# A change to a kernel

A Trainium2 kernel in Tile. Each change is traced through the code before it is run; then its result is given, and at the end why.

## The inputs

From the reference program:

~~~python
D_MODEL = 2048
BATCH = 1
SEQ = 256
DEPTH = 2
DEC_BATCH = 8
DEC_SEQ = 8
PAST_LEN = 1024
PAGE_SIZE = 128
N_META = 16
N_MIXERS = 2
N_HGRN_LAYERS = (DEPTH + 1) // 2
N_SWA_LAYERS = DEPTH // 2
HGRN_EXPAND = 128
HGRN_WIDTH = D_MODEL
HGRN_HEADS = HGRN_WIDTH // HGRN_EXPAND
HGRN_DK = HGRN_EXPAND
HGRN_DV = HGRN_WIDTH // HGRN_HEADS
HGRN_CHUNK = 64
SWA_HEAD_DIM = 64
SWA_Q_HEADS = D_MODEL // SWA_HEAD_DIM
SWA_KV_HEADS = SWA_Q_HEADS // 8
SWA_GROUP = SWA_Q_HEADS // SWA_KV_HEADS
SWA_WIDTH = SWA_Q_HEADS * SWA_HEAD_DIM
SWA_KV_WIDTH = SWA_KV_HEADS * SWA_HEAD_DIM
SWA_SCALE = SWA_HEAD_DIM ** -0.5
WINDOW = 128
SWA_BLOCK = 128
DEEPNORM_ALPHA = (2.0 * DEPTH) ** 0.25
DEEPNORM_BETA = (8.0 * DEPTH) ** -0.25
LN_EPS = 1e-5
RMS_EPS = 1e-6
kernel_name = 'hybrid_hgrn2_swa_sink_deepnorm_step'
_drawn_inputs = setup_inputs
def setup_inputs(seed: int = 0) -> dict:
    key = jax.random.key(seed)
    ks = jax.random.split(key, 16)
    nrm = jax.random.normal
    f32 = jnp.float32
    swa_in_width = 2 * SWA_WIDTH + 2 * SWA_KV_WIDTH
    return {
        'x_prompt': nrm(ks[0], (BATCH, SEQ, D_MODEL), f32),
        'x_sample': nrm(ks[1], (DEC_BATCH, DEC_SEQ, D_MODEL), f32),
        'state_hgrn': 0.5 * nrm(ks[2], (N_HGRN_LAYERS, DEC_BATCH, HGRN_HEADS, HGRN_DK, HGRN_DV), f32),
        'cache_swa_k': nrm(ks[3], (N_SWA_LAYERS, DEC_BATCH, WINDOW, SWA_KV_HEADS, SWA_HEAD_DIM), f32),
        'cache_swa_v': nrm(ks[4], (N_SWA_LAYERS, DEC_BATCH, WINDOW, SWA_KV_HEADS, SWA_HEAD_DIM), f32),
        'meta_tokens': nrm(ks[5], (N_META, D_MODEL), f32),
        'hgrn_w_in': nrm(ks[6], (N_HGRN_LAYERS, D_MODEL, 4 * HGRN_WIDTH), f32) * D_MODEL ** -0.5,
        'hgrn_lb_logits': 0.1 * nrm(ks[7], (DEPTH + 1, HGRN_WIDTH), f32),
        'hgrn_norm_w': 1.0 + 0.02 * nrm(ks[8], (N_HGRN_LAYERS, HGRN_HEADS, HGRN_DV), f32),
        'hgrn_w_out': nrm(ks[9], (N_HGRN_LAYERS, HGRN_WIDTH, D_MODEL), f32) * (HGRN_WIDTH ** -0.5 * DEEPNORM_BETA),
        'swa_w_in': nrm(ks[10], (N_SWA_LAYERS, D_MODEL, swa_in_width), f32) * D_MODEL ** -0.5,
        'swa_sinks': 0.5 * nrm(ks[11], (N_SWA_LAYERS, SWA_Q_HEADS), f32),
        'swa_w_out': nrm(ks[12], (N_SWA_LAYERS, SWA_WIDTH, D_MODEL), f32) * (SWA_WIDTH ** -0.5 * DEEPNORM_BETA),
        'ln_g': 1.0 + 0.02 * nrm(ks[13], (DEPTH, D_MODEL), f32),
        'ln_b': 0.02 * nrm(ks[14], (DEPTH, D_MODEL), f32),
    }
def setup_inputs(seed=0):
    import zlib
    import numpy as np
    out = dict(_drawn_inputs(seed))
    spreads = {}
    factors = {}
    for name, (base, spread) in spreads.items():
        noise = np.random.default_rng([zlib.crc32(name.encode()), seed]).standard_normal(out[name].shape)
        drawn = base * np.exp(spread * noise) if base else spread * noise
        out[name] = __import__('jax').numpy.asarray(drawn.astype(out[name].dtype))
    for name, factor in factors.items():
        out[name] = (out[name] * factor).astype(out[name].dtype)
    return out
~~~

## The kernel

This version passes the check below. Parts that the changes do not touch are left out, as marked.

~~~python
import math
from contextlib import ExitStack
import numpy as np
import concourse.bass as bass
import concourse.tile as tile
from concourse import mybir
from concourse.masks import make_identity
F32 = mybir.dt.float32
F32R = mybir.dt.float32r
U8 = mybir.dt.uint8
AF = mybir.ActivationFunctionType
ALU = mybir.AluOpType
AX = mybir.AxisListType
PSUM = bass.MemoryType.PSUM
P = 128
D = 2048
KT = D // P
# ... lines 18 to 22 left out
TY = T - TM
# ... lines 24 to 27 left out
KC = 4
NKC = KT // KC
BIG = 1e30
def level_masks():
# ... lines 32 to 66 left out
                            else:
                                ok = s // 8 == c // 8
                    m[p, 480 + blk * 128 + j * 32 + c] = ok
# ... lines 70 to 77 stand in the diff
    dist = (i + 16) - a
    f[:, 8:152] = np.where((dist >= 0) & (dist < 128), 0.0, -BIG)
    b = np.arange(256)[None, :]
# ... lines 81 to 85 left out
    for q in range(2):
        kb, kt = np.divmod(np.arange(64)[None, :], 8)
        f[:, 536 + 64 * q:600 + 64 * q] = np.where((kb == 4 * q + i // 32) & (kt <= t), 0.0, -BIG)
    return f
class Stream:
# ... lines 91 to 100 left out
    def add(self, tiles, kouter=False, last_first=True):
# ... lines 102 to 110 left out
    def spawn(self, g):
        self.side.append([self.tick, g])
    def raw(self, n, eng=None):
        e = self.e
        while self.nr < min(n, len(self.cseq)):
            t, kc = self.cseq[self.nr]
            rk = t.get("rk", 2)
            if kc % rk == 0:
                r = t.get("pool", e.wraw).tile([P, rk * KC, P], F32, tag="raw", name=f"raw_{t['name']}_{kc}")
                src = t["w"][kc * KC * P:(kc + rk) * KC * P, t["col"]:t["col"] + P].rearrange("(k p) c -> p k c", p=P)
# ... lines 121 to 124 left out
    def conv_hi(self, n):
        e = self.e
        while self.nh < min(n, len(self.cseq)):
            t, kc = self.cseq[self.nh]
            self.raw(self.nh + 1)
            hi = e.wcv.tile([P, KC, P], F32R, tag="whi", name=f"whi_{t['name']}_{kc}")
# ... lines 131 to 133 left out
    def conv(self, n):
        e = self.e
        while self.nc < min(n, len(self.cseq)):
            t, kc = self.cseq[self.nc]
            self.conv_hi(self.nc + 1)
            lo = e.wcv.tile([P, KC, P], F32R, tag="wlo", name=f"wlo_{t['name']}_{kc}")
            hi = t.pop(("hi", kc))
            e.nc.vector.tensor_tensor(lo, t.pop(("raw", kc)), hi.bitcast(F32), op=ALU.subtract)
# ... lines 142 to 157 left out
    def run(self):
        e = self.e
        nc = e.nc
        while self.i < len(self.seq):
# ... lines 162 to 166 left out
            if "ps" not in t:
                bank, tag = t.get("bank", (e.pj, "pj"))
# ... lines 169 to 174 left out
            hi, lo = t.pop(("hl", kc))
            for kk in range(KC):
# ... lines 177 to 180 left out
                first, last = t["done"] == 1, t["done"] == KT
# ... lines 182 to 192 left out
def hybrid_trunk(tc, x_prompt, x_sample, state_hgrn, cache_k, cache_v, meta, w_in0, lb_logits, norm_w, w_out0,
# ... lines 194 to 200 left out
    with es:
        es.enter_context(tc.manual_schedule())
        pool = lambda name, bufs=1, **kw: es.enter_context(tc.tile_pool(name=name, bufs=bufs, **kw))
        cp = pool("const")
# ... lines 205 to 213 stand in the diff
            return mm.tile([P, 512], F32, tag="mm", name=name)
        xh = [xp.tile([P, TX], F32R, tag=f"xh{k}", name=f"xh{k}") for k in range(KT)]
# ... lines 216 to 222 stand in the diff
        nc.vector.memset(mhalf, -0.5)
        st = Stream(e)
        def split(hi, lo, src):
            nc.scalar.copy(hi, src)
            nc.vector.tensor_tensor(lo, src, hi.bitcast(F32), op=ALU.subtract)
# ... lines 228 to 234 left out
        hp1 = hes.enter_context(tc.tile_pool(name="hg1", bufs=1))
        hp = hes.enter_context(tc.tile_pool(name="hg2", bufs=2))
# ... lines 237 to 239 left out
        def tile_of(name, col, w, hi, lo, epi, t0=0, n=T):
            return {"name": name, "col": col, "w": w, "xh": hi, "xl": lo, "epi": epi, "t0": t0, "n": n}
        xc = {}
        def load_x(c0, n):
            t = xin.tile([P, 3, n * P], F32, tag=f"xin{c0}", name=f"xin{c0}")
            cs = slice(c0 * P, (c0 + n) * P)
# ... lines 246 to 250 left out
        def trans_x(k):
            t = xc[k]
            ps = pm(f"xT{k}")
            nc.tensor.transpose(ps[:, 80:208], t[:, 0, :], ident)
            nc.tensor.transpose(ps[:, 208:336], t[:, 1, :], ident)
            nc.tensor.transpose(ps[:, 0:80], t[0:80, 2, :], ident[0:80, 0:80])
            nc.scalar.copy(xh[k][:, 0:NP], ps[:, NS:T])
            nc.scalar.copy(xh[k][:, NP:T], ps[:, 0:NS])
            nc.vector.tensor_tensor(xl[k][:, 0:NP], ps[:, NS:T], xh[k][:, 0:NP].bitcast(F32), op=ALU.subtract)
            nc.vector.tensor_tensor(xl[k][:, NP:T], ps[:, 0:NS], xh[k][:, NP:T].bitcast(F32), op=ALU.subtract)
# ... lines 261 to 267 stand in the diff
            nc.tensor.matmul(pw[:, 0:128], ones, ones, start=True, stop=True)
        ready = {}
        hd = {}
        one = {}
        for nm, w in (("f", 384), ("qp", 448), ("iT", 384), ("at", 3 * 132), ("a32", 96), ("sq0", 256),
                      ("sq1", 256), ("qi0", 177), ("qi1", 177), ("w64", 64)):
            one[nm] = hp1.tile([P, w], F32, tag=nm, name=nm)
            nc.gpsimd.memset(one[nm], 1.0 if nm == "w64" else 0.0)
        kx, qx = [], []
        for q in range(1, 4):
# ... lines 278 to 299 stand in the diff
        e3 = ct("e3", [P, 48])
        mx = ct("mx", [P, H])
        nw = tv[:, 48:64]
        lng = [tv[:, 64:80], tv[:, 80:96]]
        lnb = [tv[:, 96:112], tv[:, 112:128]]
        def prologue():
            trans_x(3)
            yield 8
            for k in range(KC, KT):
                trans_x(k)
                yield 2 if k < 2 * KC - 1 else 4
                if k == 5:
# ... lines 312 to 316 left out
                    nc.gpsimd.dma_start(mkf[:, 0:864], masks)
                    nc.gpsimd.dma_start(cst, consts)
                if k == 12:
                    ps = pm("tv_ps")
                    nc.tensor.transpose(ps[:, :P], vecs, ident)
                    nc.vector.tensor_copy(tv, ps[:, :P])
                    nc.vector.tensor_tensor(mx, tv[:, 0:16], tv[:, 16:32], op=ALU.max)
                    nc.vector.tensor_tensor(mx, mx, tv[:, 32:48], op=ALU.max)
# ... lines 325 to 333 stand in the diff
                    nc.vector.tensor_tensor(mx, e3[:, 0:16], e3[:, 16:32], op=ALU.add)
                    nc.vector.tensor_tensor(mx, mx, e3[:, 32:48], op=ALU.add)
                    nc.vector.reciprocal(mx, mx)
                    nc.vector.tensor_tensor(lb, e3[:, 0:16], mx, op=ALU.mult)
                    nc.vector.tensor_scalar(oml, lb, -1.0, 1.0, op0=ALU.mult, op1=ALU.add)
            e.DC = 7
            while st.nc < 12:
                yield 0
            nc.vector.tensor_copy(mk, mkf[:, 0:864])
            xes.close()
            open_oh()
        def padded(dst, src, func):
            func(dst[:, 0:288], src[:, 0:288])
            func(dst[:, 288:384].rearrange("p (j w) -> p j w", w=32)[:, :, 0:16],
                 src[:, 288:336].rearrange("p (j w) -> p j w", w=16))
# ... lines 349 to 352 left out
        def epi_f(h):
            def epi(ps):
# ... lines 355 to 357 left out
                kr = hp.tile([P, 384], F32, tag="kr", name=f"kr{h}")
                d["kr"] = kr
                def chain():
                    yield 2
                    nc.vector.tensor_scalar(f, f, oml[:, h:h + 1], lb[:, h:h + 1], op0=ALU.mult, op1=ALU.add)
                    nc.vector.tensor_scalar(kr, f, -1.0, 1.0, op0=ALU.mult, op1=ALU.add)
                st.spawn(chain())
            return epi
        def epi_q(h):
            def epi(ps):
                d = head_state(h)
                padded(d["qp"], ps, lambda o, i: nc.scalar.copy(o, i))
                st.spawn(head_chain(h))
            return epi
        def epi_i(h):
# ... lines 373 to 388 stand in the diff
                d = head_state(h)
                sg = hp.tile([P, T], F32, tag="sg", name=f"sg{h}")
# ... lines 391 to 395 left out
                def chain():
                    yield 2
                    nc.vector.tensor_tensor(sg, sg, ps, op=ALU.mult)
                    ready["g", h] = True
                st.spawn(chain())
# ... lines 401 to 424 left out
        tails = {}
# ... lines 426 to 428 left out
        def head_chain(h):
            d = head_state(h)
            kr, qp, a32, sq, qi = d["kr"], d["qp"], d["a32"], d["sq"], d["qi"]
            at = d["at"].rearrange("p (b w) -> p b w", b=3)
            kk = [kr] + kx
            qq = [qp] + qx
            def level(pl, o, li, wide=True):
                k, q = kk[min(li, 3)], qq[min(li, 3)]
                for blk in range(3):
                    for j in range(4 if blk < 2 or wide else 1):
                        c = blk * 128 + j * 32
                        nc.tensor.matmul(pl[32 * j:32 * j + 32, o + blk * 32:o + blk * 32 + 32], k[:, c:c + 32],
                                         q[:, c:c + 32], start=True, stop=True, tile_position=(0, 32 * j),
                                         skip_group_check=True)
# ... lines 443 to 456 left out
            k8, q8 = kk[3], qq[3]
            fs = hp.tile([P, 8], F32, tag="fs", name=f"fs{h}")
            t8 = tot[8]
            nc.gpsimd.tensor_copy(fs[:, 0:2], t8[:, 34:36])
            nc.gpsimd.tensor_copy(fs[:, 2:8].rearrange("p (j s) -> p j s", s=2),
                                  t8[:, 36:48].rearrange("p (j s) -> p j s", s=4)[:, :, 0:2])
            w64 = d["w64"]
            nc.gpsimd.tensor_copy(w64.rearrange("p (b t) -> p b t", t=8)[:, :, 7], fs)
# ... lines 465 to 467 left out
            for s in range(2):
                nc.gpsimd.tensor_tensor(sq[:, 64:256].rearrange("p (j w) -> p j w", w=64)[:, :, 40 * s:40 * s + 8],
# ... lines 470 to 479 stand in the diff
            adv(h - 1)
            adv(h - 2)
            yield 1
            update(k8, q8, 8, t8, 272)
# ... lines 484 to 486 left out
            for li in range(4):
                pick(pa, 96 * li, li)
            adv(h - 1)
            yield 2
            t16 = tot[16][:, 16:17]
            update(k8, q8, 16, tot[16], 256, kk[1], qq[1])
            tot[32] = total(h, 16, tot[16], 256)
            nc.vector.tensor_scalar(qq[1][:, 271:272], q8[:, 271:272], t16, None, op0=ALU.mult)
# ... lines 495 to 499 left out
            t128 = hp.tile([P, 2], F32, tag="t128", name=f"t128_{h}")
            nc.vector.tensor_tensor(t128[:, 0:1], t64[:, 2:3], t64[:, 3:4], op=ALU.mult)
# ... lines 502 to 504 left out
            nc.vector.tensor_tensor(halves(kr, 0, 64, 256), halves(k64, 0, 64, 256),
                                    t64.rearrange("p (b two) -> p b two", two=2)[:, :, 1:2].to_broadcast([P, 2, 64]),
                                    op=ALU.mult)
# ... lines 508 to 514 stand in the diff
            pb = lv.tile([P, 512], F32, tag="lv", name=f"lv{h}_b")
            d["pb"] = pb
            level(pb, 0, 4, wide=False)
            for blk in range(2):
                for a in range(2):
                    c = blk * 128 + 64 * a
                    nc.tensor.matmul(pb[64 * a:64 * a + 32, 96 + blk * 32:128 + blk * 32], kk[1][:, c:c + 32],
                                     qq[1][:, c + 31:c + 63], start=True, stop=True, tile_position=(0, 64 * a),
                                     skip_group_check=True)
                for a in range(2):
                    c = blk * 128
                    nc.tensor.matmul(pb[32 * a:32 * a + 32, 160 + 64 * blk:224 + 64 * blk],
                                     kk[2][:, c + 32 * a:c + 32 * a + 32], qq[2][:, c + 63:c + 127], start=True,
                                     stop=True, tile_position=(0, 32 * a), skip_group_check=True)
# ... lines 529 to 542 stand in the diff
                nc.scalar.copy(at[64 * a:64 * a + 32, 0:2, 64 * a + 32:64 * a + 64],
                               pb[64 * a:64 * a + 32, 96:160].rearrange("p (b w) -> p b w", b=2))
            nc.scalar.copy(at[0:64, 0:2, 64:128], pb[0:64, 160:288].rearrange("p (b w) -> p b w", b=2))
            for blk in range(3):
                o = 1 if blk < 2 else 0
                nc.vector.copy_predicated(
                    at[:, blk, o:o + 128].rearrange("p (j w) -> p j w", w=32),
                    mk[:, 480 + blk * 128:608 + blk * 128].rearrange("p (j w) -> p j w", w=32),
                    a32[:, blk * 32:blk * 32 + 32].unsqueeze(1).to_broadcast([P, 4, 32]))
            V = hp1.tile([P, 3, P], F32, tag="V", name=f"V{h}")
# ... lines 553 to 571 stand in the diff
                yield 2
                adv(h - 1)
                return
# ... lines 575 to 585 left out
            adv(h)
            yield 3
            adv(h)
# ... lines 589 to 619 stand in the diff
            for s in range(2):
                for j in range(4):
                    b = 2 * j + s
                    nc.tensor.matmul(po[32 * j:32 * j + 32, 256:384], sq[:, 32 * b:32 * b + 32], s0[:, b, :],
                                     start=s == 0, stop=False, tile_position=(0, 32 * j), skip_group_check=True)
            for j, c in ((0, 145), (1, 128)):
                nc.tensor.matmul(po[32 * j:32 * j + 32, 256:384], qi[:, c:c + 32], S[:, 1, :], start=False,
                                 stop=False, tile_position=(0, 32 * j), skip_group_check=True)
            for j in (2, 3, 0, 1):
                nc.tensor.matmul(po[32 * j:32 * j + 32, 256:384], at[:, 2, 32 * j:32 * j + 32], V[:, 2, :],
                                 start=False, stop=True, tile_position=(0, 32 * j), skip_group_check=True)
            nc.tensor.matmul(po[:, 128:256], at[:, 1, 0:128], V[:, 1, :], start=True, stop=False,
                             skip_group_check=True)
            nc.tensor.matmul(po[:, 128:256], qi[:, 0:128], S[:, 0, :], start=False, stop=True, skip_group_check=True)
            nc.tensor.matmul(po[:, 0:128], at[:, 0, 0:128], V[:, 0, :], start=True, stop=True, skip_group_check=True)
# ... lines 635 to 646 left out
            pt = hd[h + 1]["pb"] if h < H - 1 else pm(f"pt{h}")
            for j in range(3):
                nc.tensor.transpose(pt[:, j * P:(j + 1) * P], osc[:, j, :], ident)
            yield
            og = hp1.tile([P, T], F32, tag="og", name=f"og{h}")
# ... lines 652 to 659 left out
            split(oh[h], ol[h], og)
        tiles = {}
        for h in range(H):
# ... lines 663 to 668 stand in the diff
            t["pool"] = wst
        st.add(first, kouter=True)
        st.add([tiles[nm, h] for h in range(1, H) for nm in "fqig"])
        st.raw(1, nc.scalar)
# ... lines 673 to 675 left out
        st.raw(4)
        load_x(4, 4)
        st.raw(8)
        load_x(8, 4)
        st.raw(10)
        load_x(12, 4)
        st.conv(1)
# ... lines 683 to 694 left out
        def epi_z(j):
            def epi(ps):
                if "z2" not in zst:
                    st.drain()
                    hes.close()
                    zp = zes.enter_context(tc.tile_pool(name="z", bufs=1))
                    zst["z2"] = zes.enter_context(tc.tile_pool(name="z2", bufs=2))
# ... lines 702 to 705 left out
        def z_chain(j, ps):
# ... lines 707 to 711 left out
            nc.vector.scalar_tensor_tensor(z, xl[j][:, 0:T].bitcast(F32), ALPHA, z, op0=ALU.mult, op1=ALU.add)
# ... lines 713 to 719 left out
            else:
                dl = zst["z2"].tile([P, T], F32, tag="dl", name=f"dl{j}")
                nc.vector.tensor_tensor(dl, z, mean, op=ALU.subtract)
                nc.vector.scalar_tensor_tensor(mean, dl, 1.0 / (j + 1), mean, op0=ALU.mult, op1=ALU.add)
                nc.scalar.activation(dl, dl, AF.Square, scale=math.sqrt(j / (j + 1.0)))
            nc.vector.tensor_tensor(xl[j], zg, xh[j].bitcast(F32), op=ALU.subtract)
            if j > 0:
                yield 1
                (nc.gpsimd if j < KT - 1 else nc.vector).tensor_tensor(m2, m2, dl, op=ALU.add)
# ... lines 729 to 734 stand in the diff
            mean, m2 = zst["mean"], zst["m2"]
            yield 6
            ps = pm("ln_mean")
# ... lines 738 to 741 left out
            nc.vector.tensor_tensor(dev, mean, nmb, op=ALU.add)
            nc.scalar.activation(dev, dev, AF.Square, scale=4.0)
            nc.vector.tensor_tensor(m2, m2, dev, op=ALU.add)
            yield 4
            pv = pm("ln_var")
            blks = ((0, 128), (128, 128), (256, 80))
            for j, (o, n) in enumerate(blks):
                nc.tensor.matmul(pv[0:n, j:j + 1], m2[:, o:o + n], ones[:, 0:1], start=True, stop=True,
                                 skip_group_check=True)
            rs = ct("ln_rs", [P, 3])
# ... lines 752 to 757 left out
            for j, (o, n) in enumerate(blks):
                dgs.append(zst["z2"].tile([P, P], F32, tag=f"dg{j}", name=f"dg{j}", bufs=1))
# ... lines 760 to 762 left out
            for j, (o, n) in enumerate(blks):
                nc.tensor.matmul(pb[:, o:o + n], ones[0:n, :], dgs[j][0:n, 0:n], start=True, stop=True,
                                 skip_group_check=True)
            yield 1
            nc.scalar.copy(rbc, pb[:, :T])
        def unfold(dst, ps, n0, n, name, eng=None):
# ... lines 769 to 808 left out
        def epi_k(i):
            def epi(ps):
                if i == 0:
                    st.drain()
# ... lines 813 to 817 left out
                def chain():
                    yield from unfold(kT, ps, 0, T, f"k{i}")
                    nc.sync.dma_start(ksw[64:128, :], kT[0:64, :])
                    nc.sync.dma_start(ksw[0:64, :], kT[64:128, :])
                    yield 2
                    pt = pm(f"kt{i}")
                    nc.tensor.transpose(pt[:, 0:128], kT[:, 144:272], ident)
                    nc.tensor.transpose(pt[0:64, 128:256], kT[:, 272:336], ident)
                    def spread(src, u, half):
                        q, r = 2 * i + u, slice(64 * half, 64 * half + 64)
                        split(L["kzh", q][r, :], L["kzl", q][r, :], src[r, 0:NP])
                        nc.gpsimd.tensor_copy(L["knz", q][r, :], src[r, NP:T])
                    spread(kT, 0, 0)
                    spread(kT, 1, 1)
                    yield 1
                    cs = slice(128 * i, 128 * i + 128)
                    nc.scalar.copy(L["km2"][:, cs], pt[:, 0:128])
                    nc.scalar.copy(L["ks"][:, cs], pt[0:64, 128:256])
                    if i == 1:
                        out_cache(kp_out, ks_out, cache_k, L["km2"], L["ks"])
                    yield 8
                    spread(ksw, 0, 1)
                    spread(ksw, 1, 0)
# ... lines 841 to 848 left out
        def epi_v(i):
            def epi(ps):
                vT = L["ap"].tile([P, T], F32, tag="kT", name=f"vT{i}")
                def chain():
                    yield from unfold(vT, ps, 0, T, f"v{i}")
                    pt = pm(f"vt{i}")
                    nc.tensor.transpose(pt[:, 0:128], vT[:, 16:144], ident)
                    nc.tensor.transpose(pt[:, 128:256], vT[:, 144:272], ident)
                    nc.tensor.transpose(pt[0:16, 256:384], vT[:, 0:16], ident)
                    v2 = L["ap"].tile([P, P], F32, tag="v2", name=f"v2_{i}", bufs=1)
                    nc.vector.tensor_copy(v2.rearrange("p (u t) -> p u t", u=2),
                                          vT[:, 272:336].unsqueeze(1).to_broadcast([P, 2, 64]))
                    nc.tensor.transpose(pt[:, 384:512], v2, ident)
                    yield 1
                    cs = slice(128 * i, 128 * i + 128)
                    nc.scalar.copy(L["vm1"][:, cs], pt[:, 0:128])
                    nc.scalar.copy(L["vm2"][:, cs], pt[:, 128:256])
                    nc.scalar.copy(L["vm0"][0:16, cs], pt[0:16, 256:384])
                    for u in range(2):
                        nc.scalar.copy(L["vs"][64 * u:64 * u + 64, u, cs], pt[64 * u:64 * u + 64, 384:512])
                    if i == 1:
                        out_cache(vp_out, vs_out, cache_v, L["vm2"], L["vs"][:, 0])
                    yield 1
# ... lines 872 to 922 left out
        def visit(n, qq=None):
# ... lines 924 to 929 left out
            if n < KT:
                qh, ql = qq
                kh, kl = L["kzh", n // 4], L["kzl", n // 4]
                pa = [lv.tile([P, 512], F32, tag="lv", name=f"s{c}{n}") for c in "ab"]
                for o, w, t0, k0 in ((0, 144, 0, 0), (144, 256, 128, 16)):
                    for i, (a, b) in enumerate(((ql, kh), (qh, kl), (qh, kh))):
                        for h in range(2):
                            r = halves2[h]
                            nc.tensor.matmul(pa[h][:, o:o + w], a[r, t0:t0 + 128], b[r, k0:k0 + w], start=i == 0,
                                             stop=i == 2, tile_position=(64 * h, 0), skip_group_check=True)
            j = n - 1
            if 0 <= j < KT:
                sm = L["p", j]
                p1, p2 = pm(f"p1_{j}"), pm(f"p2_{j}")
                for h in range(2):
                    nc.tensor.transpose(p1[:, 256 * h:256 * h + 128], sm[:, h, 16:144], ident)
                    nc.tensor.transpose(p1[:, 256 * h + 128:256 * h + 256], sm[:, h, 144:272], ident)
                for h in range(2):
                    nc.tensor.transpose(p2[:, 128 * h:128 * h + 128], sm[:, h, 272:400], ident)
                    nc.tensor.transpose(p2[0:16, 256 + 128 * h:384 + 128 * h], sm[:, h, 0:16], ident)
            px = None
# ... lines 951 to 957 stand in the diff
                            nc.tensor.transpose(px[:, 128 * i:128 * i + 128], cd[:, i].rearrange("p h d -> p (h d)"),
                                                ident)
                    else:
                        for i in range(3):
                            nc.tensor.transpose(px[:, 128 * i:128 * i + 128],
                                                L["sp", q, u][:, 128 * i:128 * i + 128], ident)
            po = None
            j2 = n - 2
            if j2 >= 0:
                po = pm(f"ao{j2}")
            if 0 <= j2 < KT:
                vs = slice(64 * (j2 // 4), 64 * (j2 // 4) + 64)
                t1, t2 = L["t1", j2], L["t2", j2 % 2]
                for v, t, c0, o, w in (("vm1", t1, 0, 0, 256), ("vm2", t2, 0, 128, 128), ("vm0", t2, 256, 0, 128)):
                    for h in range(2):
                        nc.tensor.matmul(po[halves2[h], o:o + w], L[v][:, vs], t[:, c0 + w * h:c0 + w * h + w],
                                         start=v == "vm1", stop=v != "vm1", tile_position=(0, 64 * h),
                                         skip_group_check=True)
# ... lines 976 to 1038 left out
        def sample_scores(q, u):
            ap = L["ap"]
            knz, qs = L["knz", q], L["qs", q]
            ps = [lv.tile([P, 512], F32, tag="lv", name=f"ss{c}{q}_{u}") for c in "ab"]
            for own in range(2):
                for i in range(4):
                    for h in range(2):
                        r = halves2[h]
                        o, w = ((0, 64)[h], 128) if not own else ((128, 0)[h], 64)
                        nc.tensor.matmul(ps[h][32 * i:32 * i + 32, o:o + w], qs[r, 4 * u + i],
                                         knz[r, :] if own else L["kzs", u][r, i], start=True, stop=True,
                                         tile_position=(64 * h, 32 * i), skip_group_check=True)
# ... lines 1051 to 1063 left out
        def epi_gg(j):
            def epi(ps):
                g = L["gp"].tile([P, TY], F32, tag="g", name=f"g1_{j}")
                def chain():
                    yield from unfold(g, ps, TM, TY, f"g{j}", eng=nc.gpsimd)
                    while L["att"]:
                        yield 0
                    if "oh1" not in L:
                        aes.close()
                        op1 = les.enter_context(tc.tile_pool(name="ohl1", bufs=1))
                        L["gs"] = res.enter_context(tc.tile_pool(name="gs", bufs=2, side="right"))
                        L["oh1"] = [op1.tile([P, TY], F32R, tag=f"ph{k}", name=f"ph{k}") for k in range(KT)]
                        L["ol1"] = [op1.tile([P, TY], F32R, tag=f"pl{k}", name=f"pl{k}") for k in range(KT)]
                    sg = L["gs"].tile([P, TY], F32, tag="gsig", name=f"gsig{j}")
                    nc.scalar.activation(sg, g, AF.Sigmoid)
                    nc.vector.tensor_tensor(g, g, L["oT"][:, j, :], op=ALU.mult)
                    yield 2
                    nc.vector.tensor_tensor(g, g, sg, op=ALU.mult)
                    split(L["oh1"][j], L["ol1"][j], g)
                    for nm, k in (("xh", "oh1"), ("xl", "ol1")):
                        gated[nm] = L[k]
                    L["ngate"] += 1
# ... lines 1086 to 1090 left out
        Y = {}
# ... lines 1092 to 1109 left out
        def open_y():
            res.close()
            yp = yes.enter_context(tc.tile_pool(name="y", bufs=1))
            Y["p2"] = yes.enter_context(tc.tile_pool(name="y2", bufs=3))
# ... lines 1114 to 1122 left out
        def epi_y(j):
            def epi(ps):
                while "z" not in Y:
                    st.step()
                def chain():
                    yield 1 + 4 * j if j < 3 else 1
                    z = Y["p2"].tile([P, 3 * P], F32, tag="z1", name=f"z1_{j}")
                    r = Y["r", j]
                    nc.vector.scalar_tensor_tensor(z[:, 0:256], r[:, 0:256], ALPHA, ps[:, 0:256], op0=ALU.mult,
                                                   op1=ALU.add)
                    nc.vector.scalar_tensor_tensor(z[:, 256:384].rearrange("p (u t) -> p u t", u=2),
                                                   r[:, 256:320].unsqueeze(1).to_broadcast([P, 2, 64]), ALPHA,
                                                   ps[:, 256:320].unsqueeze(1).to_broadcast([P, 2, 64]),
                                                   op0=ALU.mult, op1=ALU.add)
                    Y["n"] += 1
                    yield 2
                    pt = pm(f"yt{j}")
                    for b in range(3):
                        nc.tensor.transpose(pt[:, 128 * b:128 * b + 128], z[:, 128 * b:128 * b + 128], ident)
                    yield 1
                    for b in range(3):
                        o = Y["bn"][:, b, j, :] if j < KT - 1 else Y["ag"][:, b, 3:9]
                        nc.vector.bn_stats(o, pt[:, 128 * b:128 * b + 128])
                    if j == KT - 2:
                        ag = Y["ag"]
                        nc.gpsimd.memset(ag[:, :, 0:1], 128.0 * (KT - 1))
                        for b in range(3):
                            nc.vector.bn_aggr(ag[:, b, 1:3], Y["bn"][:, b, 0:KT - 1].rearrange("p c s -> p (c s)"))
                        nc.vector.tensor_scalar(ag[:, :, 2:3], ag[:, :, 2:3], 128.0 * (KT - 1), LN_EPS * D,
                                                op0=ALU.mult, op1=ALU.add)
                    if j == KT - 1:
                        stats()
                    cs = slice(128 * j, 128 * j + 128)
                    nc.vector.tensor_tensor(Y["z"][:, :, cs], pt[:, 0:256].rearrange("p (b f) -> p b f", b=2),
                                            Y["g"][:, cs].unsqueeze(1).to_broadcast([P, 2, P]), op=ALU.mult)
                    h, c = divmod(j, 8)
                    hs = slice(64 * h, 64 * h + 64)
                    nc.vector.tensor_tensor(Y["zs"][hs, 128 * c:128 * c + 128], pt[hs, 256:384], Y["g"][hs, cs],
                                            op=ALU.mult)
                st.spawn(chain())
            return epi
        def gb_parts():
# ... lines 1165 to 1172 left out
            S, M = Y["S"], Y["M"]
# ... lines 1174 to 1182 left out
            for c in range(4):
                cs = slice(512 * c, 512 * c + 512)
                hi = Y["p2"].tile([96, 512], F32R, tag="gbh", name=f"gbh{c}", bufs=1)
# ... lines 1186 to 1190 left out
        def stats():
            M, S = Y["M"], Y["S"]
# ... lines 1193 to 1204 left out
            nc.vector.scalar_tensor_tensor(z0, Y["g"][:, 0:512], nm[:, 0:1], z0, op0=ALU.mult, op1=ALU.add)
            Sv = S.rearrange("p (b c) -> p b c", b=3)[:, :, 0:10].rearrange("p b (u c) -> p b u c", u=2)
            rb = rstd.unsqueeze(2).to_broadcast([P, 3, 2])
# ... lines 1208 to 1210 left out
            nc.vector.tensor_tensor(Sv[:, :, :, 1], nmx, Sv[:, :, :, 0].bitcast(F32), op=ALU.subtract)
            pS = pm("pS")
            nc.tensor.transpose(pS[0:96, 0:128], S.bitcast(F32), ident)
# ... lines 1214 to 1216 left out
            nc.vector.scalar_tensor_tensor(z0, z0, rstd[:, 0:1], Y["b"], op0=ALU.mult, op1=ALU.add)
            nc.sync.dma_start(y_prompt[0, 0:128, 0:512], z0)
        def final_norm():
            rstd, SL = Y["rstd"], Y["SL"]
# ... lines 1221 to 1227 stand in the diff
            R = []
            for i, (b, c) in enumerate(todo):
                R.append(pools[i][0].tile([P, 512], F32, tag=pools[i][1], name=f"R{i}"))
                n = 5 if b < 2 else 10
                nc.tensor.matmul(R[i], SL[32 * b:32 * b + n, :], Y["gb"][32 * b:32 * b + n, 512 * c:512 * c + 512],
                                 start=True, stop=True, tile_position=(32 * b, 0))
            late = []
            for i, (b, c) in enumerate(todo):
                zz = part(b, c)
                if b == 1 and c:
                    r = Y["g"][:, 512 * c:512 * c + 512]
                    nc.scalar.copy(r, R[i])
                    nc.gpsimd.tensor_tensor(zz, zz, r, op=ALU.add)
                    late.append((c, zz))
                    continue
                nc.vector.scalar_tensor_tensor(zz, zz, rstd[:, b:b + 1], R[i], op0=ALU.mult, op1=ALU.add)
# ... lines 1244 to 1256 left out
        st.add(kt[:1], last_first=False)
        st.add(kt[1:] + vt + qt + gt)
        yt = [tile_of(f"y{j}", j * P, w_out1[0], None, None, epi_y(j), 0, TY) for j in range(KT)]
        def before_y(kc):
            while not gated:
                st.step()
            if "n" not in Y:
                Y["n"] = 0
                Y["p1"] = yes.enter_context(tc.tile_pool(name="y1", bufs=4))
                st.spawn(residuals())
                st.spawn(opening())
# ... lines 1268 to 1273 stand in the diff
        st.drain()
        final_norm()
        yes.close()
# ... lines 1277 to 1286 left out
def kernel(**inputs):
# ... lines 1288 to 1293 left out
    for name, a in vals:
        arrays[f"in_{name}_dram"] = a
        args.append(nc.dram_tensor(f"in_{name}_dram", a.shape, mybir.dt.from_np(a.dtype), kind="ExternalInput").ap())
    for i, (shape, dtype) in enumerate(_OUTS):
        dt = mybir.dt.from_np(np.dtype(dtype))
        args.append(nc.dram_tensor(f"out_{i}_dram", shape, dt, kind="ExternalOutput").ap())
# ... lines 1300 to 1303 left out
~~~

## The check

Each version is built for the chip and then run in the instruction-level simulator with its race detector on. The run must end, and the outputs must be finite and agree with the reference within bounds. A version can fail by a data race, a semaphore race, a deadlock, NaN or inf, wrong values, a read of memory that it has not written, or a refusal by the build. The simulator fills memory that was never written with NaN and refuses most reads of bytes that still belong to an earlier tile. Tile gives a tile its slot at its first write; tiles of one tag take their slots in the order in which the code first writes them, while other ready work may be reordered; a deadlock over slots is found when the kernel is built.

## Change 1, to the kernel above

~~~diff
--- before.py
+++ after.py
@@ -70,8 +70,11 @@
     return m
 def constants():
     f = np.zeros((P, 664), np.float32)
-    for row in range(16, 112):
-        f[row, (row - 16) % 32 // 8] = 1.0
+    for row in range(P):
+        g, r = divmod(row, 32)
+        c = r // 8 - 1 if g == 0 else r // 8 + 1
+        if c < 3:
+            f[row, max(c, 0)] = 1.0
     f[[2, 4, 34, 36, 66, 68, 71, 73], 4] = -1.0
     i = np.arange(P)[:, None]
     a = np.arange(144)[None, :]
@@ -205,9 +208,9 @@
         xp = pool("xhl")
         e.wraw = pool("wraw", 4)
         e.wcv = pool("wcv", 10)
-        e.pj = pool("pj", 3, space=PSUM)
+        e.pj = pool("pj", 2, space=PSUM)
         lv = pool("lv", 2, space=PSUM)
-        mm = pool("mm", 3, space=PSUM)
+        mm = pool("mm", 4, space=PSUM)
         def ct(name, shape, dt=F32):
             return cp.tile(shape, dt, tag=name, name=name)
         def pm(name):
@@ -216,7 +219,6 @@
         xl = [xp.tile([P, TX], F32R, tag=f"xl{k}", name=f"xl{k}") for k in range(KT)]
         ident = ct("ident", [P, P])
         make_identity(nc, ident)
-        identr = ct("identr", [P, P], F32R)
         ones = ct("ones", [P, P])
         nc.vector.memset(ones, 1.0)
         mhalf = ct("mhalf", [P, 4])
@@ -261,7 +263,7 @@
         warm = ct("warm", [P, 1])
         vecs = ct("vecs", [P, P])
         mk = ct("mk", [P, 5 * 96 + 384], U8)
-        mkf = hp1.tile([P, 1024], F32, tag="vm", name="mkf")
+        mkf = hp1.tile([P, 864], F32, tag="mkf", name="mkf")
         cst = ct("cst", [P, 664])
         pw = pm("pw")
         for _ in range(8):
@@ -278,22 +280,6 @@
             for l, nm, w in ((kx, "kx", 384), (qx, "qx", 448)):
                 l.append(hp1.tile([P, w], F32, tag=f"{nm}{q}", name=f"{nm}{q}"))
                 nc.gpsimd.memset(l[-1], 0.0)
-        zero = one["at"]
-        K2 = hp1.tile([P, P], F32, tag="K2", name="K2")
-        nc.gpsimd.memset(K2, 0.0)
-        kS = hp1.tile([P, 2, 112], F32R, tag="kS", name="kS")
-        vS = hp1.tile([P, 2, 112], F32R, tag="vS", name="vS")
-        def hi_parts(dst, src, places):
-            for u, view in ((0, src[:, 272:304].rearrange("p (j c) -> p j c", j=2)),
-                            (1, src[:, 320:384].rearrange("p (j w) -> p j w", w=32)[:, :, 0:16])):
-                for o in places:
-                    nc.scalar.copy(dst[:, u, o:o + 32].rearrange("p (j c) -> p j c", j=2), view)
-        def lo_parts(dst, src, o):
-            for u, view in ((0, src[:, 272:304].rearrange("p (j c) -> p j c", j=2)),
-                            (1, src[:, 320:384].rearrange("p (j w) -> p j w", w=32)[:, :, 0:16])):
-                nc.vector.tensor_tensor(dst[:, u, o:o + 32].rearrange("p (j c) -> p j c", j=2), view,
-                                        dst[:, u, 16:48].bitcast(F32).rearrange("p (j c) -> p j c", j=2),
-                                        op=ALU.subtract)
         tv = ct("tv", [P, P])
         lb = ct("lb", [P, H])
         oml = ct("oml", [P, H])
@@ -325,9 +311,6 @@
                     for j in range(3):
                         nc.vector.tensor_tensor(e3[:, j * 16:j * 16 + 16], tv[:, j * 16:j * 16 + 16], mx,
                                                 op=ALU.subtract)
-                    nc.scalar.copy(identr, ident)
-                    for t in (kS, vS):
-                        nc.scalar.copy(t, zero[:, 0:224].rearrange("p (u c) -> p u c", u=2))
                 if k == 13:
                     nc.scalar.activation(e3, e3, AF.Exp)
                 if k == 14:
@@ -373,16 +356,7 @@
             def epi(ps):
                 d = head_state(h)
                 padded(d["iT"], ps, lambda o, i: nc.scalar.copy(o, i))
-                def chain():
-                    yield 2
-                    while h and ("v", h - 1) not in ready:
-                        yield 0
-                    hi_parts(vS, d["iT"], (16, 48))
-                    yield 2
-                    lo_parts(vS, d["iT"], 80)
-                    yield 2
-                    ready["i", h] = True
-                st.spawn(chain())
+                ready["i", h] = True
             return epi
         def epi_g(h):
             def epi(ps):
@@ -470,10 +444,7 @@
                                         q8[:, 288:384].rearrange("p (j w) -> p j w", w=32)[:, :, 8 * s:8 * s + 8],
                                         w64[:, 16:64].rearrange("p (j w) -> p j w", w=16)[:, :, 8 * s:8 * s + 8],
                                         op=ALU.mult)
-            hi_parts(kS, k8, (16, 80))
-            yield 2
-            lo_parts(kS, k8, 48)
-            yield 2
+            yield 3
             pa = lv.tile([P, 512], F32, tag="lv", name=f"lv{h}_a")
             for li in range(4):
                 level(pa, 96 * li, li)
@@ -508,7 +479,6 @@
             nc.scalar.copy(halves(kr, 0, 64, 256, True), halves(k64, 0, 64, 256, True))
             nc.vector.tensor_scalar(qi[:, 64:128], qq[2][:, 191:255], t64[:, 2:3], None, op0=ALU.mult)
             nc.scalar.copy(qi[:, 0:64], qq[2][:, 127:191])
-            nc.scalar.copy(kS[:, 0, 0:16].bitcast(F32), k8[:, 256:272])
             yield 5
             while ("i", h) not in ready:
                 yield 0
@@ -529,14 +499,11 @@
             adv(h - 1)
             iT = d["iT"]
             pk = pm(f"pk{h}")
-            for j in range(2):
-                nc.tensor.transpose(pk[:, j * P:(j + 1) * P], kr[:, j * P:(j + 1) * P], ident)
-                nc.tensor.transpose(pk[0:112, (j + 2) * P:(j + 3) * P], kS[:, j, :].bitcast(F32), ident)
+            for j in range(3):
+                nc.tensor.transpose(pk[:, j * P:(j + 1) * P], (kr if j < 2 else k8)[:, j * P:(j + 1) * P], ident)
             pv = pm(f"pv{h}")
             for j in range(3):
                 nc.tensor.transpose(pv[:, j * P:(j + 1) * P], iT[:, j * P:(j + 1) * P], ident)
-            for u, dst in ((0, pv[0:112, 384:512]), (1, pa[0:112, 384:512])):
-                nc.tensor.transpose(dst.bitcast(F32R), vS[:, u, :], identr)
             yield 1
             pick(pb, 0, 4, wide=False)
             for a in range(2):
@@ -553,19 +520,16 @@
             K = hp1.tile([P, 2, P], F32, tag="K", name=f"K{h}")
             nc.scalar.copy(V.rearrange("p j v -> p (j v)"), pv[:, 0:384])
             nc.scalar.copy(K.rearrange("p j v -> p (j v)"), pk[:, 0:256])
-            nc.scalar.copy(K2[0:16, :], pk[0:16, 256:384])
-            Vs = hp1.tile([112, 2, P], F32, tag="Vs", name=f"Vs{h}")
-            Ks = hp1.tile([112, 2, P], F32R, tag="Ks", name=f"Ks{h}")
-            nc.scalar.copy(Vs[:, 0, :], pv[0:112, 384:512])
-            nc.scalar.copy(Vs[:, 1, :], pa[0:112, 384:512])
-            nc.scalar.copy(Ks.rearrange("p j v -> p (j v)"), pk[0:112, 256:512])
-            vm = hp1.tile([P, 8, P], F32R, tag="vm", name=f"vm{h}")
-            for u in range(2):
-                nc.gpsimd.tensor_tensor(vm[0:112, 4 * u:4 * u + 4, :],
-                                        Vs[:, u, :].unsqueeze(1).to_broadcast([112, 4, P]),
-                                        cst[0:112, 0:4].unsqueeze(2).to_broadcast([112, 4, P]), op=ALU.mult)
+            Kp = [hp1.tile([P, P], F32R, tag=f"K{c}", name=f"K{c}{h}") for c in "hl"]
+            Vp = [hp1.tile([P, P], F32R, tag=f"V{c}", name=f"V{c}{h}") for c in "hl"]
+            vm = [hp1.tile([P, 3, P], F32R, tag=f"vm{c}", name=f"vm{c}{h}") for c in "hl"]
+            for (hi, lo), src in ((Kp, pk), (Vp, pv)):
+                split(hi, lo, src[:, 256:384])
+            for m, v in zip(vm, Vp):
+                nc.gpsimd.tensor_tensor(m, v.bitcast(F32).unsqueeze(1).to_broadcast([P, 3, P]),
+                                        cst[:, 0:3].unsqueeze(2).to_broadcast([P, 3, P]), op=ALU.mult)
             ready["v", h] = True
-            tails[h] = head_tail(h, at, V, K, Ks, vm, fs, t16, t128)
+            tails[h] = head_tail(h, at, V, K, Kp, vm, fs, t16, t128)
             if h < H - 1:
                 yield 2
                 adv(h - 1)
@@ -589,31 +553,34 @@
             for w in (4, 3, 2, 1):
                 yield w
                 adv(h)
-        def head_tail(h, at, V, K, Ks, vm, fs, t16, t128):
+        def head_tail(h, at, V, K, Kp, vm, fs, t16, t128):
             d = head_state(h)
             s0, sq, qi = d["s0"], d["sq"], d["qi"]
             psp = pm(f"psp{h}")
-            for j, (a, v) in enumerate(((K[:, 0, :], V[:, 0, :]), (K[:, 1, :], V[:, 1, :]), (K2, V[:, 2, :]))):
-                nc.tensor.matmul(psp[:, j * P:(j + 1) * P], a, v, start=True, stop=True, skip_group_check=True)
-            pss = []
-            for u in range(2):
-                pss.append(pm(f"pss{h}_{u}"))
-                nc.tensor.matmul(pss[u], Ks[:, u, :], vm[0:112, 4 * u:4 * u + 4, :].rearrange("p b v -> p (b v)"),
-                                 start=True, stop=True)
+            for j in range(2):
+                nc.tensor.matmul(psp[:, j * P:(j + 1) * P], K[:, j, :], V[:, j, :], start=True, stop=True,
+                                 skip_group_check=True)
+            pss = [pm(f"pss{h}_{j}")[:, 0:384 if j == 0 else 256] for j in range(3)] + [psp[:, 256:512]]
+            for i, (a, b) in enumerate(((1, 0), (0, 1), (0, 0))):
+                for j in range(4):
+                    r = slice(32 * j, 32 * j + 32)
+                    nc.tensor.matmul(pss[j], Kp[a][r, :],
+                                     vm[b][r, 0 if j == 0 else 1:3, :].rearrange("p b v -> p (b v)"), start=i == 0,
+                                     stop=i == 2, tile_position=(32 * j, 0), skip_group_check=True)
             yield
             S = hp1.tile([P, 2, P], F32, tag="S", name=f"S{h}")
             nc.scalar.copy(S[:, 0, :], psp[:, 0:P])
             nc.vector.scalar_tensor_tensor(S[:, 1, :], S[:, 0, :], t128[:, 0:1], psp[:, P:2 * P], op0=ALU.mult,
                                            op1=ALU.add)
             sp = hp1.tile([P, P], F32, tag="sp", name=f"sp{h}")
-            nc.vector.scalar_tensor_tensor(sp, S[:, 1, :], t16, psp[:, 2 * P:3 * P], op0=ALU.mult, op1=ALU.add)
+            nc.vector.scalar_tensor_tensor(sp, S[:, 1, :], t16, pss[0][:, 0:P], op0=ALU.mult, op1=ALU.add)
             nc.sync.dma_start(st_p[0, 0, h], sp)
             ns = hp1.tile([P, 8, P], F32, tag="ns", name=f"ns{h}")
             nc.gpsimd.tensor_tensor(ns, s0, fs.unsqueeze(2).to_broadcast([P, 8, P]), op=ALU.mult)
             yield
-            for u in range(2):
-                nu = ns[:, 4 * u:4 * u + 4, :].rearrange("p b v -> p (b v)")
-                nc.vector.tensor_tensor(nu, nu, pss[u], op=ALU.add)
+            for j in range(4):
+                nu = ns[:, 2 * j:2 * j + 2, :].rearrange("p b v -> p (b v)")
+                nc.vector.tensor_tensor(nu, nu, pss[j][:, 128 if j == 0 else 0:], op=ALU.add)
             nc.sync.dma_start(st_s[0, :, h].rearrange("b k v -> k b v"), ns)
             yield
             po = pm(f"po{h}")
@@ -663,6 +630,7 @@
             for nm, off, epi in (("f", 1, epi_f), ("q", 0, epi_q), ("i", 2, epi_i), ("g", 3, epi_g)):
                 tiles[nm, h] = tile_of(f"{nm}{h}", off * D + h * P, w_in0[0], xh, xl, epi(h))
         first = [tiles[nm, 0] for nm in "fqig"]
+        first[2]["bank"] = lv, "lv"
         first[3]["bank"] = lv, "lv"
         for t in first:
             t["rk"] = 1
@@ -729,6 +697,7 @@
             if j == KT - 1:
                 yield from ln_stats()
         zt = [tile_of(f"z{j}", j * P, w_out0[0], oh, ol, epi_z(j)) for j in range(KT)]
+        zt[2]["bank"] = lv, "lv"
         st.add(zt[:3], kouter=True)
         st.add(zt[3:])
         def ln_stats():
@@ -951,7 +920,7 @@
             for kind in ("keys", "trans"):
                 if kind in todo:
                     q, u = todo[kind]
-                    px = e.pj.tile([P, 512], F32, tag="pj", name=f"{'ck' if kind == 'keys' else 'st'}{q}_{u}")
+                    px = pm(f"{'ck' if kind == 'keys' else 'st'}{q}_{u}")
                     if kind == "keys":
                         cd = L["cd", u]
                         for i in range(4):
@@ -1221,7 +1190,7 @@
             ys = y_sample.rearrange("b s d -> (b s) d")
             todo = [(0, 1), (1, 1), (2, 0), (0, 2), (1, 2), (2, 1), (0, 3), (1, 3), (1, 0)]
             pools = [(e.pj, "pj"), (e.pj, "pj"), (lv, "lv"), (lv, "lv"), (mm, "mm"), (mm, "mm"), (mm, "mm"),
-                     (e.pj, "pj"), (e.pj, "pj")]
+                     (mm, "mm"), (e.pj, "pj")]
             part = lambda b, c: Y["z"][:, b, 512 * c:512 * c + 512] if b < 2 else Y["zs"][:, 512 * c:512 * c + 512]
             for c in range(1, 4):
                 nc.scalar.activation(part(1, c), part(1, c), AF.Copy, scale=rstd[:, 1:2])
@@ -1268,6 +1237,7 @@
             for t in yt:
                 t["xh"], t["xl"] = gated["xh"], gated["xl"]
         yt[0]["before"] = before_y
+        yt[2]["bank"] = mm, "mm"
         st.add(yt[:3], kouter=True)
         st.add(yt[3:])
         st.run()
~~~

### Trace

1. Hunks in order.
   - `constants()`: columns 0:3 of `f` become a row selector.
   - Pools: `pj` 3→2, `mm` 3→4.
   - `identr` goes.
   - `mkf` gets its own tag at 864 wide.
   - `K2`, `kS`, `vS`, `hi_parts` and `lo_parts` go, with their initialisers.
   - `epi_i` sets `ready["i", h]` at once.
   - Two `yield 2` become one `yield 3`.
   - `pk` takes three transposes, the third from `k8`.
   - `Kp`, `Vp` and `vm` become hi/lo pairs.
   - `head_tail` runs 12 row-tiled matmuls into `pss`.
   - `first[2]` and `zt[2]` move to `lv`, `yt[2]` to `mm`, `px` to `mm`.
   - In `final_norm`, R7 moves to `mm`.

2. Selector. Block 2 holds columns 256:384: rows 0-15 are prompt tokens 256-271, rows 16-31 the first 16 sample tokens. Then `padded` puts 16 samples at 32, 64 and 96, each followed by 16 pads. Group 0: r 0-7 gives c=-1 and r 8-15 gives 0, both column 0; r 16-23 column 1; r 24-31 column 2. Groups 1-3: r 0-7 column 1, r 8-15 column 2, r 16+ gives 3 or 4 and is skipped. Pads are all zero. The -1.0 entries stay in column 4. The layout matches.

3. PSUM total: 2+2+4 = 8 banks, as before (3+2+3). It fits exactly.

4. SBUF. Removed: identr 512, K2 512, kS 896, vS 896, Vs 1024, Ks 1024, old vm 4096 (shared with mkf): 8960 bytes. Added: mkf 3456, four 512 tiles 2048, two vm 3072: 8576. The sum falls by 384.

5. Does `k8[:, 256:384]` hold at the late transpose what `kS` held? `kS` took samples before `update(k8, q8, 8, t8, 272)` and columns 256:272 after it. The calls carry bounds 272 and 256, and the level-16 call writes to `kk[1]`. The body of `update` is left out; the bounds point away from columns 272+. `level(pb, 0, 4, wide=False)` still reads `k8` up to 288 just before the transposes, with no yield between, so no other chain intervenes. Columns 256:272 were last copied to `kS` before the `yield 5`, and the printed lines from there to `pk` write no `k8`.

6. Pad columns of `k8` now reach `Kp`. They come from `nc.gpsimd.memset(l[-1], 0.0)` and whatever updates do; `level(pa, ...)` already multiplies them. V pads come from the zeroed `one["iT"]`, and `vm` is zero on pad rows. A finite K times zero adds nothing.

7. The split. `split(hi, lo, src[:, 256:384])`: ScalarE reads PSUM, VectorE subtracts with one PSUM input. That meets the Trainium skill's limit of one PSUM tensor input for a VectorE instruction. The GpSimd product reads only `v` and `cst`, both SBUF. `cst` is loaded by `dma_start(cst, consts)` in the prologue, and Tile orders the read. Three products lo·hi, hi·lo, hi·hi replace the fp32 `K2` product, with accuracy like the projections.

8. Matmul slices. `0 if j == 0 else 1:3` parses as lower bound then 3: j=0 gives 3·128 = 384 columns, j=1..3 give 256. Outputs: 384, 256, 256 and `psp[:, 256:512]` = 256. Each fits a bank. Reads: j=0 takes 128:384 into `ns[:, 0:2]`, j=3 takes all into `ns[:, 6:8]`. Prompt state reads `pss[0][:, 0:P]`. Batches 0..7 land in order.

9. Do row tiles collide or clear bits? In each i round the row tiles 0, 32, 64, 96 write four different banks, as the Trainium skill requires of different row tiles. Bank `psp` also takes two full-array matmuls. Those are closed groups (start and stop), issued first, and matmuls start and complete in program order. Then `pss[3]` starts once (i=0) and accumulates twice, with no other start in that bank between. Clearing bits leaves the data of columns 0:256. A full-height matmul occupies row group 96 itself, so it is not a second independent row tile. Row start 96 is among the legal 0/32/64/96.

10. mm slots. Step A of the tail holds psp plus three: 4 of 4, formerly 3 of 3. `pk` and `pv` come after the `adv(h - 1)` that is the third printed advance, where `pss` is read. `psp` is now read in that third step rather than only the second, but no printed line allocates mm between. `po(h-1)` is allocated by the next `adv(h - 1)`, just before `pk` and `pv`. If `po(h-1)` is still held when A(h) allocates, five tiles want four slots, as four wanted three before; its reader needs only an earlier matmul, so no cycle.

11. Removed waits. `("v", h - 1)` guarded `vS`, which is gone. `iT` is written at the same trace point as before, and the chain of head h reaches its `pv` transposes a tick earlier (3 against 4), so the next head's overwrite is no nearer.

12. `first`: f0, q0 in pj, i0, g0 in lv. i0 is read in its epilogue and g0 two ticks later; `pa0` and `pb0` follow a longer chain. `pa` now ends at its `pick`, since the old transposes into `pa[0:112, 384:512]` are gone.

13. `zt[2]` in lv: can z2 strand head 15? z2 lives until `oh[15]`. Lv order normally is pa14, pb14, pa15, pb15. If z2 were first written before pa15, pa15 would want pb14's slot. The transposes of head 13 into pb14 come from `adv(h - 2)` after `level(pa, ...)` on the same queue: a cycle. If z2 comes after pa15, it waits for `pick(pa15)` or for pb14, neither needing z2, and pb15 gets the other slot. Between q15 and z2 stand tiles i15 and g15 plus z0 and z1. The yields before `pa` are partly in left-out lines, so the order is not proved.

14. `yt[2]` in mm: y2 is held from its first chunk through the rest of the k-outer group and about 9 ticks more, leaving three mm slots as before.

15. `visit`: p1, p2, px, po want four mm slots, and there are four. Readers are left out, but no tile exceeds the count in one visit of one kind.

16. `final_norm`: mm gets R4-R7, four of four. pj gets R0, R1, R8: R8 waits for the VectorE read of R0, which needs only R0. No cycle.

17. `mkf`: DMA writes 0:864 and `mk` copies 0:864, matching the new width. No reader of `identr`, `K2`, `kS` or `vS` remains in the printed code.

18. Weighing. Values, space, legality and accumulation flags close on printed lines. The riskiest new access is `pss[3]` inside bank `psp`, closed by the single `start=i == 0` after two completed groups. What remains is the slot order of z2 against pa15, a possible deadlock that no printed line establishes. The forecast is a pass.

Verdict before the run: it passes the check (chance of passing: 74 in 100).

### Result

The version passed the check. It also gave the right result on a Trainium2 chip.

## Why change 1 passed

A near version deadlocked:

~~~text
DeadlockException: Deadlock detected!
Tile pj_z2_8609 (needed by I-8610, InstMatmult from kernel.py::185) is waiting for a slot of tag 'pj' of pool 'pj' (bufs=2); all of that tag's slots are held by pj_z0_8454, pj_z1_8549.
Tile raw_z4_0_8642 (needed by I-8643, InstDMACopy from kernel.py::124) is waiting for a slot of tag 'raw' of pool 'wraw' (bufs=4); all of that tag's slots are held by raw_z1_2_8212, raw_z2_2_8236, raw_z3_0_8430, raw_z3_2_8545.
If the tiles on a line above must be live at the same time, raise bufs= for their tag or give some of them another tag.
  line 1269, in kernel: with tile.TileContext(nc) as tc:
~~~

From that version to this one:

~~~diff
--- before.py
+++ after.py
@@ -698,4 +698,5 @@
                 yield from ln_stats()
         zt = [tile_of(f"z{j}", j * P, w_out0[0], oh, ol, epi_z(j)) for j in range(KT)]
+        zt[2]["bank"] = lv, "lv"
         st.add(zt[:3], kouter=True)
         st.add(zt[3:])
~~~

The tightest place is PSUM slots. `e.pj = pool("pj", 2, space=PSUM)` leaves two slots, while `st.add(zt[:3], kouter=True)` runs three output tiles in step over k. Each keeps its bank until all of its k-chunks are added (`t["done"] == KT`). The line that keeps this right is `zt[2]["bank"] = lv, "lv"`, read by `t.get("bank", (e.pj, "pj"))`.

The near version differs by that line alone. Its message says `pj_z2_8609` waits while `pj_z0_8454` and `pj_z1_8549` hold both slots. The later chunks of z0 and z1 stand behind z2's first matmul, so neither slot is freed. `Stream.add` is not printed, but the held raw tiles fit that order: `raw_z1_2` and `raw_z2_2` are still held ahead of `raw_z3_0` and `raw_z3_2`. The weight wait of `raw_z4_0` is likely a consequence: nothing downstream drains.

The rule comes from the message and the code: tiles that must be live together may not outnumber their tag's slots. With z2 in `lv`, `pj` holds just z0 and z1. The other two k-outer groups are moved likewise, `first[2]` to `lv` and `yt[2]` to `mm`; leaving those out was not run.

The trace in hindsight. The forecast was right. No step states why z2 had to leave `pj`: three k-outer tiles against two slots. Step 13 came nearest, asking whether z2 in `lv` could strand head 15, and left it unproved; the build settles that it does not.

Step 13, "plus z0 and z1": under `kouter=True` just their first chunks likely precede z2, not the tiles. Step 5, "no other chain intervenes": `adv(h - 1)` stands between `level(pb, 0, 4, wide=False)` and the `pk` transposes. Step 18, "close on printed lines": the values do not, since step 5 rests on the body of `update`, which is left out.

The byte sums, 8960 removed and 8576 added, recount correctly. Steps 5, 10, 13 and 15 rested partly on left-out lines; the pass settles their slot and value doubts for this build.

To carry over. When a change cuts a PSUM pool's slots, count the accumulators that each k-outer group keeps open at once, and check that any beyond the new count is given a bank in another pool whose slots come free without it.
